# A change to a kernel

A Trainium2 kernel in Tile. Each change is traced through the code before it is run; then its result is given, and at the end why.

## The inputs

From the reference program:

~~~python
D_MODEL = 1024
BATCH = 1
SEQ = 1024
DEPTH = 1
SB_HEADS = 4
SB_HD = 128
SB_W = SB_HEADS * SB_HD
SB_BLOCK = 128
GDN_HEADS = 4
GDN_HD = 128
GDN_W = GDN_HEADS * GDN_HD
GDN_CONV = 4
GDN_CHUNK = 64
GLA_HEADS = 4
GLA_KD = 128
GLA_VD = 256
GLA_KW = GLA_HEADS * GLA_KD
GLA_VW = GLA_HEADS * GLA_VD
GLA_RANK = 16
GLA_TAU = 16.0
GLA_CHUNK = 64
N_BRANCH = 3
RMS_EPS = 1e-6
L2_EPS = 1e-6
IN_SPLITS = (SB_W, SB_W, SB_W, SB_W,
             GDN_W, GDN_W, GDN_W, GDN_W, GDN_HEADS, GDN_HEADS,
             GLA_KW, GLA_KW, GLA_VW, GLA_VW, GLA_RANK,
             N_BRANCH * D_MODEL)
N_IN = sum(IN_SPLITS)
kernel_name = "hybrid_sb_gdn_gla_adaln"
_drawn_inputs = setup_inputs
def setup_inputs(seed: int = 0) -> dict:
    key = jax.random.key(seed)
    ks = jax.random.split(key, 24)
    L, D = DEPTH, D_MODEL
    nrm = lambda k, shape, s: jax.random.normal(k, shape, jnp.float32) * s
    dt = jnp.exp(jax.random.uniform(ks[10], (L, GDN_HEADS), jnp.float32,
                                    minval=math.log(1e-3), maxval=math.log(1e-1)))
    return {
        "x": nrm(ks[0], (BATCH, SEQ, D), 1.0),
        "c": nrm(ks[1], (BATCH, D), 1.0),
        "ada_w": nrm(ks[2], (L, D, 3 * D), 0.5 * D ** -0.5),
        "ada_b": nrm(ks[3], (L, 3 * D), 0.02),
        "norm_g": 1.0 + nrm(ks[4], (L, D), 0.02),
        "w_in": nrm(ks[5], (L, D, N_IN), D ** -0.5),
        "sb_qnorm": 1.0 + nrm(ks[6], (L, SB_HD), 0.02),
        "sb_knorm": 1.0 + nrm(ks[7], (L, SB_HD), 0.02),
        "gdn_conv": nrm(ks[8], (L, GDN_CONV, 3 * GDN_W), GDN_CONV ** -0.5),
        "gdn_a_log": jnp.log(jax.random.uniform(ks[9], (L, GDN_HEADS), jnp.float32,
                                                minval=1.0, maxval=16.0)),
        "gdn_dt_bias": dt + jnp.log(-jnp.expm1(-dt)),
        "gdn_onorm": 1.0 + nrm(ks[11], (L, GDN_HD), 0.02),
        "gla_w2": nrm(ks[12], (L, GLA_RANK, GLA_KW), GLA_RANK ** -0.5),
        "gla_b": nrm(ks[13], (L, GLA_KW), 0.1),
        "gla_onorm": 1.0 + nrm(ks[14], (L, GLA_VD), 0.02),
        "merge_b": nrm(ks[15], (L, N_BRANCH * D), 0.1),
        "proj_sb": nrm(ks[16], (L, SB_W, D), SB_W ** -0.5),
        "proj_gdn": nrm(ks[17], (L, GDN_W, D), GDN_W ** -0.5),
        "proj_gla": nrm(ks[18], (L, GLA_VW, D), GLA_VW ** -0.5),
        "w_out": nrm(ks[19], (L, D, D), D ** -0.5),
    }
def setup_inputs(seed=0):
    import zlib
    import numpy as np
    out = dict(_drawn_inputs(seed))
    spreads = {}
    factors = {'ada_b': 3.805,
     'norm_g': 8.0,
     'sb_qnorm': 8.0,
     'sb_knorm': 8.0,
     'gdn_a_log': 3.799,
     'gdn_onorm': 8.0,
     'gla_b': 8.0,
     'gla_onorm': 8.0,
     'merge_b': 8.0}
    for name, (base, spread) in spreads.items():
        noise = np.random.default_rng([zlib.crc32(name.encode()), seed]).standard_normal(out[name].shape)
        drawn = base * np.exp(spread * noise) if base else spread * noise
        out[name] = __import__('jax').numpy.asarray(drawn.astype(out[name].dtype))
    for name, factor in factors.items():
        out[name] = (out[name] * factor).astype(out[name].dtype)
    return out
~~~

## The kernel

This version passes the check below. Parts that the changes do not touch are left out, as marked.

~~~python
import math
from contextlib import ExitStack
import numpy as np
import concourse.bass as bass
import concourse.bacc as bacc
import concourse.tile as tile
from concourse import mybir
from concourse._compat import with_exitstack
from concourse.bass_utils import run_bass_kernel_spmd
F32 = mybir.dt.float32
F32R = mybir.dt.float32r
BF16 = mybir.dt.bfloat16
AF = mybir.ActivationFunctionType
ALU = mybir.AluOpType
AX = mybir.AxisListType
P = 128
D = 1024
T = 1024
KT = D // P
HALF = 512
NH = 4
RANK = 16
CH = T // P
NEG = -1.0e30
EPS = 1e-6
EARLY = [(g, d) for g in (1, 0, 2) for d in range(KT)]
FILL = (5, 1, 4, 0, 0, 0, 0, 0, 0, 4)
PLAIN = (2, 2)
O_SQ, O_SK, O_SV, O_SZ = 0, 512, 1024, 1536
O_DQ, O_DK, O_DV, O_DZ = 2048, 2560, 3072, 3584
O_DB, O_DA = 4096, 4100
O_LQ, O_LK, O_LV, O_LZ, O_LR = 4104, 4616, 5128, 6152, 7176
O_MG = 7192
COLS = {}
for _name, _n in (("norm_g", 8), ("ada_b", 24), ("sb_qnorm", 1), ("sb_knorm", 1), ("conv", 48),
                  ("gdn_onorm", 1), ("gla_b", 4), ("gla_onorm", 2), ("merge_b", 24),
                  ("a_log", 1), ("dt_bias", 1)):
    COLS[_name] = sum(v[1] for v in COLS.values()), _n
NCOL = sum(v[1] for v in COLS.values())
CONST = {}
for _name, _n in (("ident", 128), ("strict", 128), ("inclT", 128), ("glam", 192), ("gdnm", 32), ("par", 2), ("blk", 4)):
    CONST[_name] = sum(v[1] for v in CONST.values()), _n
NCONST = sum(v[1] for v in CONST.values())
@with_exitstack
def kernel_body(ctx: ExitStack, tc: tile.TileContext, xT: bass.AP, c: bass.AP,
                             adaT: bass.AP, w_in: bass.AP, cols: bass.AP, consts: bass.AP,
                             gla_w2: bass.AP, proj_sb: bass.AP, proj_gdn: bass.AP,
                             proj_gla: bass.AP, w_out: bass.AP, outT: bass.AP):
    nc = tc.nc
    cp = ctx.enter_context(tc.tile_pool(name="cp", bufs=1))
    hp = ctx.enter_context(tc.tile_pool(name="hp", bufs=16))
    wp = ctx.enter_context(tc.tile_pool(name="wp", bufs=6))
    mp = ctx.enter_context(tc.tile_pool(name="mp", bufs=2))
    sp = ctx.enter_context(tc.tile_pool(name="sp", bufs=2))
    pa = ctx.enter_context(tc.tile_pool(name="pa", bufs=2, space=bass.MemoryType.PSUM))
    pl = ctx.enter_context(tc.tile_pool(name="pl", bufs=3, space=bass.MemoryType.PSUM))
    pt = ctx.enter_context(tc.tile_pool(name="pt", bufs=1, space=bass.MemoryType.PSUM))
    pm = ctx.enter_context(tc.tile_pool(name="pm", bufs=2, space=bass.MemoryType.PSUM))
    dp = ctx.enter_context(tc.tile_pool(name="dp", bufs=1, space=bass.MemoryType.DRAM))
    ctx.enter_context(tc.manual_schedule(engines={mybir.EngineType.PE}))
    ONE_MID = ("w0", "w2", "w3", "w4", "w5", "w7", "v5")
    def big(tag, w=1024, dt=F32):
        return mp.tile([P, w], dt, tag=tag, name=tag, bufs=3 if tag == "u5" else 2)
    def mid(tag, w=512, dt=F32):
        return sp.tile([P, w], dt, tag=tag, name=tag, bufs=1 if tag in ONE_MID else 3 if tag in ("c0", "c8", "c9") else 2)
    def bank(pool, tag, *shape):
        return pool.tile([P, *shape], F32, tag=tag, name=tag)
    clock = [0.0]
    tr_held = [0.0]
    def tr_free():
        while tr_held[0] > clock[0]:
            yield tr_held[0] - clock[0]
    def tr_hold(ns):
        tr_held[0] = clock[0] + ns
    def mm(out, lhsT, rhs, cost, **kw):
        clock[0] += cost
        return nc.tensor.matmul(out, lhsT=lhsT, rhs=rhs, **kw)
    col = cp.tile([P, NCOL], F32, name="col")
# ... lines 79 to 86 left out
    cst = cp.tile([P, NCONST], F32, name="cst")
    nc.scalar.dma_start(out=cst, in_=consts)
    def K(name):
        o, n = CONST[name]
        return cst[:, o:o + n]
    def C(name, i=0, n=1):
        o = COLS[name][0] + i
        return col[:, o:o + n]
    ident = K("ident")
    def pe_t(out, in_):
        clock[0] += 109
        k = in_.shape[0]
        nc.tensor.transpose(out=out, in_=in_, identity=ident[:k, :k])
    identb = cp.tile([P, P], BF16, name="identb")
    nc.vector.tensor_copy(out=identb, in_=ident)
    strictb = cp.tile([P, P], BF16, name="strictb")
    nc.vector.tensor_copy(out=strictb, in_=K("strict"))
    ones = cp.tile([P, P], F32, name="ones")
    nc.vector.memset(ones, 1.0)
    one_c = ones[:, 0:1]
    eps_c = cp.tile([P, 1], F32, name="eps_c")
    nc.vector.memset(eps_c, EPS)
    mhalf = cp.tile([P, 16], F32, name="mhalf")
    nc.vector.memset(mhalf, -0.5)
    zero_c = cp.tile([P, 1], F32, name="zero_c")
    nc.vector.memset(zero_c, 0.0)
    DA = slice(64, 64 + NH)
    DB = slice(32, 32 + NH)
    na = cp.tile([P, 1], F32, name="na")
    nc.scalar.activation(out=na[DA, :], in_=C("a_log")[DA, :], func=AF.Exp)
    c_row = big("u8")
    for hf in range(2):
        sl = slice(hf * HALF, (hf + 1) * HALF)
        ps = bank(pm, "mx", HALF)
        mm(ps, ones[0:1, :], crow[0:1, sl], 858, start=True, stop=True)
        nc.scalar.activation(out=c_row[:, sl], in_=ps, func=AF.Silu)
    def split(hi, lo, raw, scale=None):
        if scale is None:
            nc.scalar.copy(out=hi, in_=raw)
            nc.vector.tensor_sub(out=lo, in0=raw, in1=hi.bitcast(F32))
        else:
            nc.scalar.activation(out=hi, in_=raw, func=AF.Copy, scale=scale)
            nc.vector.scalar_tensor_tensor(out=lo, in0=raw, scalar=scale, in1=hi.bitcast(F32),
                                           op0=ALU.mult, op1=ALU.subtract)
    def raw_tile():
        return wp.tile([P, 4, P], F32, tag="raw", name="raw", bufs=8)
    def w_tile():
        return wp.tile([P, 2, 4, P], F32R, tag="w", name="w")
    def load_raw(src, k0):
        raw = raw_tile()
        nc.sync.dma_start(out=raw, in_=src[k0 * P:(k0 + 4) * P, :].rearrange("(k p) n -> p k n", p=P))
        return raw
    def load_half(hi, lo, src, k0):
        split(hi, lo, load_raw(src, k0))
    def load_w(src, kt=KT):
        ws = []
        for k0 in range(0, kt, 4):
            w = w_tile()
            load_half(w[:, 0], w[:, 1], src, k0)
            ws.append(w)
        return ws
    def load_tm(offs):
        whi, wlo = ([w_tile().rearrange("p a k n -> p (a k n)").rearrange("p (k n) -> p k n", k=4)
                     for _ in range(2)] for _ in range(2))
        for i, o in enumerate(offs):
            cs = slice(i * P, (i + 1) * P)
            for j in range(2):
                load_half(whi[j][:, :, cs], wlo[j][:, :, cs], w_in[:, o:o + P], 4 * j)
        return whi, wlo
    h_hi, h_lo = [], []
    def run_cm(w, evac, rhs=None, kt=KT, soon=None):
        r_hi, r_lo = rhs or (h_hi, h_lo)
        late = getattr(evac, "late", None)
        for hf in range(2):
            sl = slice(hf * HALF, (hf + 1) * HALF)
            ps = bank(pa, "acc", HALF)
            n = 0
            for k in range(kt):
                for a, r in ((0, r_hi), (0, r_lo), (1, r_hi)):
                    mm(ps, w[k // 4][:, a, k % 4, :], r[k][:, sl], 216, start=(n == 0),
                       stop=(n == 3 * kt - 1))
                    n += 1
                    if n == 18 and hf == 0 and late is not None:
                        late()
                    if n % 6 == 0 and n < 3 * kt:
                        yield
            evac(hf, sl, ps)
            if hf == 0 and soon is not None:
                for _ in range(3):
                    soon()
            yield
    def run_tm(w, evac):
        whi, wlo = w
        late = getattr(evac, "late", None)
        for t2 in range(CH // 2):
            ps = bank(pa, "acc", HALF)
            for j in range(2):
                ts = slice((2 * t2 + j) * P, (2 * t2 + j + 1) * P)
                n = 0
                for k in range(KT):
                    for r, b in ((h_hi, whi), (h_hi, wlo), (h_lo, whi)):
                        mm(ps[:, j * 256:(j + 1) * 256], r[k][:, ts], b[k // 4][:, k % 4, :], 109,
                           start=(n == 0), stop=(n == 3 * KT - 1))
                        n += 1
                        if n == 12 and j == 1 and late is not None:
# ... lines 192 to 196 left out
    def cm_in(o, evac):
        return (lambda: load_w(w_in[:, o:o + P])), (lambda w: run_cm(w, evac()))
    def tm_in(offs, evac):
        return (lambda: load_tm(offs)), (lambda w: run_tm(w, evac()))
    done = {}
    def dense(units):
        groups = [(g, name, reqs) for name, gs in units for g, reqs in gs]
        loaded = [groups[0][0][0]()]
        for i, ((_, run), name, reqs) in enumerate(groups):
            if i + 1 < len(groups):
                loaded.append(groups[i + 1][0][0]())
            while not all(r in done for r in reqs):
                yield "blocked"
            yield from run(loaded[i])
            loaded[i] = None
            if i + 1 == len(groups) or groups[i + 1][1] != name:
                done[name] = clock[0]
    def emit(tasks, filler):
        live, waiting = [], list(tasks)
        while live or waiting:
            for t in list(waiting):
                name, gen, reqs, lag = t
                if all(r in done for r in reqs):
                    ready = max([done[r] for r in reqs] + [0.0]) + lag
                    live.append([ready, len(tasks) - len(waiting), name, gen()])
                    waiting.remove(t)
            live.sort(key=lambda e: e[:2])
            if not live or live[0][0] > clock[0]:
                got = next(filler, "end")
                if got not in ("blocked", "end"):
                    continue
                assert live, [t[0] for t in waiting]
                clock[0] = max(clock[0], live[0][0])
            e = live[0]
            wait = next(e[3], None)
            if wait is None:
                live.remove(e)
                done[e[2]] = clock[0]
# ... lines 235 to 238 left out
    def copy_to(dst, **kw):
        def f(hf, sl, ps):
            if kw:
                nc.scalar.activation(out=dst[:, sl], in_=ps, func=AF.Copy, **kw)
            else:
                nc.scalar.copy(out=dst[:, sl], in_=ps)
        return f
    def rstd_cols(out, ss, n, inv):
        nc.vector.tensor_scalar(out=out, in0=ss, scalar1=inv, scalar2=EPS,
                                op0=ALU.mult, op1=ALU.add)
        nc.gpsimd.tensor_tensor(out=out, in0=out, in1=mhalf[:, 0:n], op=ALU.pow)
    def v3(ap, c=4):
        return ap.rearrange("p (c t) -> p c t", c=c)
    def colb(ap, n, w):
        return ap.unsqueeze(2).broadcast_to([P, n, w])
    mod = cp.tile([P, 24], F32, name="mod")
    def conditioning(j, t_w="u6", t_p="u3"):
        aw = big(t_w)
        nc.sync.dma_start(out=aw, in_=adaT[j * P:(j + 1) * P, :])
        junk = big(t_p)
        nc.vector.tensor_tensor_reduce(out=junk, in0=aw, in1=c_row, scale=1.0, scalar=0.0,
                                       op0=ALU.mult, op1=ALU.add, accum_out=mod[:, j:j + 1])
        nc.vector.tensor_add(out=mod[:, j:j + 1], in0=mod[:, j:j + 1], in1=C("ada_b", j))
    warm = cp.tile([P, 1], F32, name="warm")
# ... lines 263 to 285 left out
    amp = cp.tile([P, KT], F32, name="amp")
# ... lines 287 to 290 left out
    for k in range(KT):
        conditioning(k)
        conditioning(8 + k)
        raw = raw_tile()
# ... lines 295 to 304 left out
        hi = hp.tile([P, T], F32R, tag="h", name="h_hi")
        lo = hp.tile([P, T], F32R, tag="h", name="h_lo")
# ... lines 307 to 334 left out
    def conv_silu(r, i, h):
        t = big(f"u{1 + i}")
        j = 4 * (4 * i + h)
        nc.vector.tensor_scalar(out=t, in0=r[:, 0:T], scalar1=C("conv", j), scalar2=None,
                                op0=ALU.mult)
        for tap in range(1, 4):
            nc.vector.scalar_tensor_tensor(out=t, in0=r[:, tap:tap + T],
                                           scalar=C("conv", j + tap), in1=t,
                                           op0=ALU.mult, op1=ALU.add)
        return t
    def silu(*ts):
        for t in ts:
            nc.scalar.activation(out=t, in_=t, func=AF.Silu)
# ... lines 348 to 352 left out
            def fz(hf, sl, ps):
                cz(hf, sl, ps)
                if hf == 1:
                    silu(*st["qkv"], z)
# ... lines 357 to 360 left out
        def f(hf, sl, ps):
            cp_(hf, sl, ps)
            if hf == 1:
                st["qkv"][i] = conv_silu(r, i, h)
        return f
    def gdn_groups(st):
        h = st["h"]
        reqs = [[f"G.{kind}{h - 2}.1"] if h >= 2 else [] for kind in "vvss"]
        return [(cm_in(o + h * P, lambda i=i: gdn_evac(st, i)), r)
                for (i, o), r in zip(((0, O_DQ), (2, O_DV), (1, O_DK), (3, O_DZ)), reqs)]
    G = [{"h": h, "qkv": [None] * 3} for h in range(NH)]
# ... lines 372 to 378 left out
    raw = big("u7").rearrange("p (k n) -> p k n", k=KT)
# ... lines 380 to 385 left out
    lr_d = dp.tile([3 * RANK, T], F32, name="lr_d")
    w2_d = dp.tile([3 * RANK, HALF], F32, name="w2_d")
# ... lines 388 to 393 left out
    gam_d = dp.tile([NH, T], F32, name="gam_d")
# ... lines 395 to 397 left out
    def small_evac(hf, sl, ps):
        raw = mid("v0")
        nc.scalar.copy(out=raw[0:96, :], in_=ps[0:96, :])
        nc.gpsimd.tensor_copy(out=rows[DB, sl], in_=raw[DB, :])
        nc.gpsimd.tensor_scalar(out=gt[0][DA, sl], in0=raw[DA, :], scalar1=C("dt_bias")[DA, :],
                                scalar2=None, op0=ALU.add)
        parts = [mid("v3", dt=F32R)[0:RANK, :] for _ in range(2)]
        split(*parts, raw[0:RANK, :])
        for i, n in enumerate((0, 1, 0)):
            nc.sync.dma_start(out=lr_d[i * RANK:(i + 1) * RANK, sl], in_=parts[n].bitcast(F32))
# ... lines 408 to 422 left out
    beta_c = cp.tile([P, CH, NH], F32, name="beta_c")
    gam_c = cp.tile([P, CH, NH], F32, name="gam_c")
    gneg_c = cp.tile([P, CH, NH], F32, name="gneg_c")
    ncoef_c = cp.tile([P, CH, NH], F32, name="ncoef_c")
# ... lines 427 to 441 left out
    g_dram = {e: dp.tile([P, T], F32, name=f"g_dram{e[0]}_{e[1]}") for e in EARLY}
    y_dram = [dp.tile([P, T], F32, name=f"y_dram{i}") for i in range(16)]
    def gdn_prep(st, q):
# ... lines 445 to 451 left out
        A = st["A"][:, hs]
# ... lines 453 to 497 left out
        ad = dp.tile([4, 8 * 2064], F32, tag="ad", name="ad", bufs=2)
        nc.sync.dma_start(out=ad[:, 0:P * P].rearrange("c (i t) -> i c t", t=P), in_=A3)
        L = mid("w0", 256)
# ... lines 501 to 520 left out
        for src in (Xl, Zl):
            xd = dp.tile([32, 256], F32, tag="xd", name="xd", bufs=4)
            nc.sync.dma_start(out=xd, in_=src[0:32, :])
            m["lanes"].append(xd)
    def gdn_inv(st, q):
# ... lines 526 to 528 left out
        A = st["A"][:, hs]
        A3 = v3(A)
        XZ = mid("w2", 256)
# ... lines 532 to 548 left out
        def blocks(ps, lhsT, rhs):
            for ch in range(4):
                for b in range(4):
                    bs = slice(32 * b, 32 * b + 32)
                    ts = slice(32 * ch, 32 * ch + 32)
                    mm(ps[bs, ts], lhsT[bs, ts], rhs[bs, ts], 34, start=True, stop=True,
                       tile_position=(32 * b, 32 * b))
        w_ps = bank(pl, "lv", P)
        blocks(w_ps, As, Zc)
        W = mid("w4", P)
        nc.scalar.copy(out=W, in_=w_ps)
# ... lines 560 to 565 left out
        QK, Z = qz[:, 0:HALF], qz[:, HALF:]
# ... lines 567 to 580 left out
        W = mid("w4", P)
# ... lines 582 to 610 left out
        nc.scalar.copy(out=W2[0:64, :], in_=w_ps[0:64, :])
# ... lines 612 to 619 left out
    def gdn_vq(st, q):
# ... lines 621 to 625 left out
        QK = m["QK"]
# ... lines 627 to 666 left out
    def gdn_scan(st, q):
# ... lines 668 to 671 left out
        S = st.get("S")
        o_ps = bank(pm, "mx", 4, P)
        for i in range(4):
            ts = slice(i * P, (i + 1) * P)
            ch = 4 * q + i
            if S is None:
                R = Vb[:, ts]
            else:
                s_ps = bank(pm, "mx", P)
                mm(s_ps, kT[:, ts], S, 218, start=True, stop=True)
                R = mid("r0", P)
# ... lines 683 to 702 left out
            S = st.get("S")
# ... lines 704 to 711 left out
        ps = bank(pt, "tr", 4, P)
# ... lines 713 to 715 left out
        sl = slice(q * HALF, (q + 1) * HALF)
# ... lines 717 to 734 left out
    def gla_groups(st):
        h = st["h"]
        def q_evac():
            st["q"] = big("u1")
            return copy_to(st["q"], scale=P ** -0.5)
        def k_evac():
            st["k"] = big("u2")
            return copy_to(st["k"])
        def z_evac(e):
            z = big(f"u{3 + e}")
            st["z"].append(z)
            cz = copy_to(z)
            def f(hf, sl, ps):
                cz(hf, sl, ps)
                if e == hf == 1:
                    silu(*st["z"])
            return f
        def v_evac():
            st["v"] = [(big(t, dt=F32R), big(t, dt=F32R)) for t in ("u7", "u8")]
            def f(t2, ps):
                o = (t2 % 2) * HALF
                split(*(t[:, o:o + HALF] for t in st["v"][t2 // 2]), ps)
            return f
# ... lines 758 to 770 left out
        sl = slice(q * HALF, (q + 1) * HALF)
# ... lines 772 to 780 left out
        ps = bank(pt, "tr", HALF)
# ... lines 782 to 794 left out
    def gla_prep(st, q):
        h = st["h"]
        sl = slice(q * HALF, (q + 1) * HALF)
# ... lines 798 to 800 left out
        def small(li, lhs, rhs):
            for i in range(4):
                for b in range(4):
                    t0 = i * P + 32 * b
                    mm(lvl[i // 2][32 * b:32 * b + 32, i % 2, li, :], lhs[:, t0:t0 + 32],
                       rhs[:, t0:t0 + 32], 34, start=True, stop=True,
                       tile_position=(0, 32 * b))
# ... lines 808 to 811 left out
        for li, s in enumerate((64, 32, 16, 8, 4, 2, 1)):
            def v4(ap):
                return ap.rearrange("p (g two u) -> p g two u", two=2, u=s)
            f = mid("v1")
# ... lines 816 to 881 left out
        nc.scalar.copy(out=a3[0:64, :, 64:128], in_=off[0:64, :, 64:128])
        nc.scalar.copy(out=a3[0:32, :, 32:64], in_=off[0:32, :, 32:64])
        nc.scalar.copy(out=a3[64:96, :, 96:128], in_=off[64:96, :, 96:128])
# ... lines 885 to 889 left out
        ps = bank(pt, "tr", 4, P)
# ... lines 891 to 894 left out
    def gla_scan(st, q):
        h = st["h"]
        qe, kdT, att, egl = st[q]
        outs = []
        def mm3(out, lhsT, rhs, start=True, stop=True):
            for n, (a, b) in enumerate(((0, 0), (0, 1), (1, 0))):
                mm(out, lhsT[a], rhs[b], 109, start=start and n == 0, stop=stop and n == 2)
        for i in range(4):
# ... lines 903 to 908 left out
            S = st.get("S")
# ... lines 910 to 947 left out
    def sb_groups(st):
        h = st["h"]
        def v_evac():
            sb_v[h // 2] = [big("u7"), big("u8")]
            def f(t2, ps):
                o = (t2 % 2) * HALF
                nc.scalar.copy(out=sb_v[h // 2][t2 // 2][:, o:o + HALF], in_=ps)
            return f
        def qk_evac():
            st["q"] = big("u1", dt=F32R), big("u0", 1032, F32R)
            st["k"] = big("u2", dt=F32R), big("u3", dt=F32R)
            pend = []
            def tail(t2, n):
                tr_hold(2750)
                tr = bank(pt, "tr", 2, 2, P)
                for i in range(4):
                    pe_t(tr[:, i % 2, i // 2, :], n[:, i * P:(i + 1) * P])
                ts = slice(t2 * 256, (t2 + 1) * 256)
                for e, (n, g) in enumerate((("q", "sb_qnorm"), ("k", "sb_knorm"))):
                    split(*(t[:, ts] for t in st[n]), tr[:, e].rearrange("p c t -> p (c t)"), C(g))
            def f(t2, ps):
                p4 = v3(ps)
                ss = mid("c2", 4)
# ... lines 971 to 979 left out
                pend.append((t2, n))
            def late():
                if pend:
                    tail(*pend.pop())
            f.late = st["late"] = late
            return f
        def z_evac():
            z = st["z"] = big("u4")
            def f(hf, sl, ps):
                nc.scalar.activation(out=z[:, sl], in_=ps, func=AF.Sigmoid)
                nc.vector.tensor_mul(out=z[:, sl], in0=z[:, sl], in1=ps)
            f.late = st["late"]
            return f
# ... lines 993 to 996 left out
        gs = [(tm_in([O_SQ + h * P, O_SK + h * P], qk_evac), rq), (cm_in(O_SZ + h * P, z_evac), rz)]
# ... lines 998 to 1000 left out
    def sb_mix(st):
# ... lines 1002 to 1027 left out
        for qb in range(CH):
# ... lines 1029 to 1047 left out
            for b0, nb, wT in wTs:
                for i in range(nb):
                    kb = b0 + i
                    v0 = (kb % 4) * 256 + (h % 2) * P
                    v = sb_v[h // 2][kb // 4][:, v0:v0 + P]
                    mm(o_ps[:, qb % 4, :], v, wT[:, i * P:(i + 1) * P], 218,
                       start=(kb == 0), stop=(kb == qb))
# ... lines 1055 to 1062 left out
    def early_part():
        if ahead:
            ahead[0]()
    def gate(gi, d):
        def evac():
            pend = []
            def f(hf, sl, ps):
                g = mid("v0")
                nc.scalar.activation(out=g, in_=ps, func=AF.Identity,
                                     bias=C("merge_b", gi * 8 + d))
                pend.append((sl, g))
                if hf == 1:
                    for sl, g in pend:
                        nc.scalar.activation(out=g, in_=g, func=AF.Sigmoid)
                        nc.sync.dma_start(out=g_dram[gi, d][:, sl], in_=g)
            return f
        o = O_MG + gi * D + d * P
        return (lambda: load_w(w_in[:, o:o + P])), (lambda w: run_cm(w, evac(), soon=early_part))
    HS = [slice(hf * HALF, (hf + 1) * HALF) for hf in range(2)]
    def fetch_gate(gi, d, tags):
        gs = [mid(t) for t in tags]
        for g, sl in zip(gs, HS):
            nc.sync.dma_start(out=g, in_=g_dram[gi, d][:, sl])
        return gs
    PRODUCTS = ("11", "s1", "s2", "s4", "s3", "12", "22")
    UNITS = ("b11", "t1", "t2", "b22", "t3", "b21", "t4")
    def strassen(src1, src2, rhs, prepare, read, before=None):
        def load():
            a = {}
            for key, k0, src in (("11", 0, src1), ("21", 0, src2), ("22", 4, src2), ("12", 4, src1)):
                a[key] = load_raw(src, k0)
            ws = []
            ahead.append(lambda: ws.append(part(a, len(ws))))
            return a, ws, prepare()
        def part(a, i):
            key = PRODUCTS[i]
            if key == "s1":
                a["s1"] = raw_tile()
                nc.vector.tensor_add(out=a["s1"], in0=a["21"], in1=a["22"])
            elif key == "s2":
                a["s2"] = raw_tile()
                nc.vector.tensor_sub(out=a["s2"], in0=a["s1"], in1=a["11"])
            elif key == "s4":
                nc.vector.tensor_sub(out=a["s2"], in0=a["12"], in1=a["s2"])
                a["s4"] = a["s2"]
            elif key == "s3":
                nc.vector.tensor_sub(out=a["21"], in0=a["11"], in1=a["21"])
                a["s3"] = a["21"]
            w = w_tile()
            split(w[:, 0], w[:, 1], a[key])
            return w
        def run(loaded):
            a, ws, context = loaded
            ahead.pop(0)
            while len(ws) < 3:
                ws.append(part(a, len(ws)))
            X, W = bank(pa, "acc", HALF), bank(pa, "acc", HALF)
            for i, unit in enumerate(UNITS):
                if before is not None:
                    before(i)
                if i + 3 < 7:
                    ws.append(part(a, i + 3))
                else:
                    early_part()
                ps = X if i in (0, 2, 4, 6) else W
                first, last = i in (0, 1, 5), i in (3, 5, 6)
                n = 0
                for p in range(4):
                    for v, r in ((0, 0), (0, 1), (1, 0)):
                        mm(ps, ws[i][:, v, p, :], rhs[p][unit][r], 216,
                           start=(first and n == 0), stop=(last and n == 11),
                           skip_group_check=True)
                        n += 1
                    if p == 1:
                        yield
                read(i, ps, context)
                yield
        return load, run
    def unit_tile(tag, dt=F32R):
        if tag == "h":
            return hp.tile([P, T], dt, tag="h", name="unit")
        return mp.tile([P, 1032 if tag == "u0" else T], dt, tag=tag, name=tag,
                       bufs=3 if tag == "u5" else 2)[:, 0:T]
    def new_unit(tag):
        u = unit_tile(tag)
        return u[:, 0:HALF], u[:, HALF:]
    def load_unit(tag, src):
        hi, lo = new_unit(tag)
        raw = lo.bitcast(F32)
        nc.sync.dma_start(out=raw, in_=src)
        nc.scalar.copy(out=hi, in_=raw)
        nc.vector.tensor_sub(out=lo, in0=raw, in1=hi.bitcast(F32))
        return hi, lo
    t_dram = {(n, p): {t: dp.tile([P, HALF], F32, name=f"{n}{t}_{p}") for t in ("t1", "t2", "t3", "t4")}
              for n in "hy" for p in range(4)}
    def differences(n, p, get):
        def flat():
            return raw_tile().rearrange("p k n -> p (k n)")
        def sub(out, a, b, t):
            nc.gpsimd.tensor_sub(out=out, in0=a, in1=b)
            nc.sync.dma_start(out=t_dram[n, p][t], in_=out)
        b12, b11 = get(flat(), 0, 1), get(flat(), 0, 0)
        sub(b11, b12, b11, "t1")
        b22 = get(flat(), 1, 1)
        sub(b12, b22, b12, "t3")
        sub(b22, b22, b11, "t2")
        b21 = get(flat(), 1, 0)
        sub(b21, b21, b22, "t4")
        return
        yield
    def h_differences(p):
        def get(out, i, j):
            k, sl = p + 4 * i, HS[j]
            nc.gpsimd.tensor_add(out=out, in0=h_hi[k][:, sl].bitcast(F32),
                                 in1=h_lo[k][:, sl].bitcast(F32))
            return out
        return differences("h", p, get)
    def y_differences(p):
        def get(out, i, j):
            nc.sync.dma_start(out=out, in_=y_dram[8 + p + 4 * i][:, HS[j]])
            return out
        return differences("y", p, get)
    h_c, gla_c, out_c = {}, {}, {}
    H_TAGS = {"t1": ("u7", "u7", "u8", "u8"), "t2": ("u0", "u0", "u1", "u1"),
              "t3": ("u2", "u2", "u3", "u3"), "t4": ("u4", "u4", "u6", "u6")}
    def h_operands():
        for p in range(4):
            h_c[p] = {name: (h_hi[k][:, sl], h_lo[k][:, sl])
                      for name, k, sl in (("b11", p, HS[0]), ("b21", p + 4, HS[0]),
                                          ("b22", p + 4, HS[1]))}
        for t in ("t1", "t2", "t3", "t4"):
            for p in range(4):
                h_c[p][t] = load_unit(H_TAGS[t][p], t_dram["h", p][t])
    def gate_pair(e1, e2):
        cols_ = [w_in[:, O_MG + gi * D + d * P:O_MG + gi * D + (d + 1) * P] for gi, d in (e1, e2)]
        def read(i, ps, c):
            if i < 3:
                r = c[i] = mid(("v2", "v3", "v1")[i])
                nc.scalar.copy(out=r, in_=ps)
                return
            b = {3: (0, 1), 4: (1, 1), 5: (0, 0), 6: (1, 0)}[i]
            if i < 6:
                g = r = c[{3: 2, 4: 1, 5: 0}[i]]
                nc.vector.tensor_add(out=r, in0=r, in1=ps)
            else:
                r, g = ps, mid("v0")
            gi, d = (e1, e2)[b[0]]
            nc.scalar.activation(out=g, in_=r, func=AF.Sigmoid, bias=C("merge_b", gi * 8 + d))
            nc.sync.dma_start(out=g_dram[gi, d][:, HS[b[1]]], in_=g)
        return strassen(*cols_, h_c, dict, read)
    merged = {}
    def block(p, i, j):
        return merged[p + 4 * i][:, HS[j]]
    GLA_TAGS = {"b11": ("u7", "u7", "u8", "u8"), "t1": ("u0", "u0", "u1", "u1"),
                "t2": ("u2", "u2", "u3", "u3"), "b22": ("u4", "u4", "u6", "u6"),
                "t3": ("u5", "u5", "u5", "h"), "b21": ("h",) * 4, "t4": ("h",) * 4}
    MERGED_TAGS = ("h", "h", "h", "h", "h", "h", "h", "u7")
    OUT_TAGS = [("h",) * 7, ("h", "h", "u5", "u5", "u5", "u8", "u8"),
                ("u0", "u0", "u1", "u1", "u2", "u2", "u7"),
                ("h", "h", "h", "h", "u3", "u3", "u4")]
    def gla_operands(names):
        for name in names:
            for p in range(4):
                if name[0] == "t":
                    src = t_dram["y", p][name]
                else:
                    src = y_dram[8 + p + 4 * (name[1] == "2")][:, HS[name[2] == "2"]]
                c = gla_c.setdefault(p, {})
                if name not in c and (GLA_TAGS[name][p] != "h") == (names is FIRST_UNITS):
                    c[name] = load_unit(GLA_TAGS[name][p], src)
    FIRST_UNITS = ("b11", "t1", "t2", "b22", "t3")
    def gla_pair(p):
        def read(i, ps, c):
            if i == 0:
                c["g"] = [fetch_gate(2, d, ("v0", "v1")) for d in (p, p + 4)]
                for d in (p, p + 4):
                    merged[d] = unit_tile(MERGED_TAGS[d], F32)
            if i < 3:
                r = c[i] = mid("v3" if i == 1 else "v2")
                nc.scalar.copy(out=r, in_=ps)
                return
            b = {3: (0, 1), 4: (1, 1), 5: (0, 0), 6: (1, 0)}[i]
            if i < 6:
                r = c[{3: 2, 4: 1, 5: 0}[i]]
                nc.vector.tensor_add(out=r, in0=r, in1=ps)
            else:
                r = ps
            nc.vector.tensor_mul(out=block(p, *b), in0=c["g"][b[0]][b[1]], in1=r)
        return strassen(*(proj_gla[:, d * P:(d + 1) * P] for d in (p, p + 4)), gla_c, dict, read)
    ys = {}
    Y_TAGS = {4: ("u8", "u0", "u1", "u2"), 0: ("u3", "u4", "u6", "h")}
    def load_y(yi):
        hi, lo = [], []
        for k, tag in enumerate(Y_TAGS[yi]):
            a, b = unit_tile(tag), unit_tile(tag)
            raw = b.bitcast(F32)
            nc.sync.dma_start(out=raw, in_=y_dram[yi + k])
            nc.scalar.copy(out=a, in_=raw)
            nc.vector.tensor_sub(out=b, in0=raw, in1=a.bitcast(F32))
            hi.append(a)
            lo.append(b)
        return hi, lo
    def proj_group(gi, proj, yi, d):
        def load():
            return load_w(proj[:, d * P:(d + 1) * P], 4)
        def run(w):
            if yi not in ys:
                ys[yi] = load_y(yi)
            g = fetch_gate(gi, d, ("v0", "v1"))
            def evac(hf, sl, ps):
                t = mid("v4")
                nc.vector.tensor_mul(out=t, in0=g[hf], in1=ps)
                add = nc.gpsimd if gi == 0 and d < 6 else nc.vector
                add.tensor_add(out=merged[d][:, sl], in0=merged[d][:, sl], in1=t)
            yield from run_cm(w, evac, ys[yi], 4, soon=early_part)
            if gi == 0 and d >= 4:
                out_operands(d - 4)
        return load, run
    def out_operands(p):
        tags = iter(OUT_TAGS[p])
        b11, b12, b21, b22 = (block(p, i, j) for i in range(2) for j in range(2))
        t1, t2 = mid("v2"), mid("v3")
        out_c[p] = {}
        def put(name, src):
            hi, lo = out_c[p][name] = new_unit(next(tags))
            split(hi, lo, src)
        put("b11", b11)
        nc.vector.tensor_sub(out=t1, in0=b12, in1=b11)
        put("t1", t1)
        nc.vector.tensor_sub(out=t2, in0=b22, in1=t1)
        put("t2", t2)
        put("b22", b22)
        nc.vector.tensor_sub(out=b12, in0=b22, in1=b12)
        nc.vector.tensor_sub(out=t2, in0=b21, in1=t2)
        put("t3", b12)
        put("b21", b21)
        put("t4", t2)
    def out_pair(p):
        ds = (p, p + 4)
        def prepare():
            xr = [[mid("v0"), mid("v1")], [mid("v2"), mid("v3")]]
            for d, row in zip(ds, xr):
                for x, sl in zip(row, HS):
                    nc.sync.dma_start(out=x, in_=xT[d * P:(d + 1) * P, sl])
            return xr
        def read(i, ps, xr):
            b = {0: (0, 0), 1: (1, 1), 2: (0, 1), 3: (0, 1), 4: (1, 1), 5: (0, 0), 6: (1, 0)}[i]
            x, d = xr[b[0]][b[1]], ds[b[0]]
            w = HALF // 2 if p == 3 and i == 6 else HALF
            for t0 in range(0, HALF, w):
                ts = slice(t0, t0 + w)
                nc.vector.scalar_tensor_tensor(out=x[:, ts], in0=ps[:, ts],
                                               scalar=mod[:, 16 + d:17 + d], in1=x[:, ts],
                                               op0=ALU.mult, op1=ALU.add)
                if i >= 3:
                    t1 = b[1] * HALF + t0
                    nc.sync.dma_start(out=outT[d * P:(d + 1) * P, t1:t1 + w], in_=x[:, ts])
        return strassen(*(w_out[:, d * P:(d + 1) * P] for d in ds), out_c, prepare, read)
    def after(fn, group):
        load, run = group
        def with_fn(w):
            fn()
            yield from run(w)
        return load, with_fn
    def final_groups():
        late = EARLY[sum(FILL):]
        plain = [gate(*e) for e in late[:PLAIN[0] + PLAIN[1]]]
        pairs = late[sum(PLAIN):]
        assert len(pairs) % 2 == 0
        gs = [after(h_operands, plain[0])] + plain[1:PLAIN[0]]
        gs += [gate_pair(*pairs[i:i + 2]) for i in range(0, len(pairs), 2)]
        gs += [after(lambda: gla_operands(FIRST_UNITS), plain[PLAIN[0]])] + plain[PLAIN[0] + 1:]
        gs += [after(lambda: gla_operands(("t3", "b21", "t4")), gla_pair(0))]
        gs += [gla_pair(p) for p in range(1, 4)]
        order = [d for p in range(4) for d in (p, p + 4)]
        gs += [proj_group(1, proj_gdn, 4, d) for d in order]
        gs += [proj_group(0, proj_sb, 0, d) for d in order]
        gs += [out_pair(p) for p in range(4)]
        return [(g, ["S.m3"]) for g in gs]
    L = [{"h": h, "z": []} for h in range(NH)]
    SB = [{"h": h} for h in range(NH)]
    def gate_cond():
        for j in range(16, 24):
            conditioning(j, "u6", "u5")
        return
        yield
    done["D.G0"] = clock[0]
    tasks = [("gates", gates, [], 0), ("cond", gate_cond, ["gates"], 1000)]
    halves = [(h, q) for h in range(NH) for q in range(2)]
    def prev(n, k, kind):
        return [f"{kind}{halves[n - k][0]}.{halves[n - k][1]}"] if n >= k else []
    for n, (h, q) in enumerate(halves):
        g, key = G[h], f"{h}.{q}"
        tasks.append((f"G.a{key}", lambda g=g, q=q: gdn_prep(g, q),
                      ["gates", "cond", f"D.G{h}"] + prev(n, 1, "G.a") + prev(n, 3, "G.s"), 3000))
        tasks.append((f"G.b{key}", lambda g=g, q=q: gdn_inv(g, q),
                      [f"G.a{key}"] + prev(n, 1, "G.b") + prev(n, 2, "G.s"),
                      22000 if n else 30000))
        tasks.append((f"G.v{key}", lambda g=g, q=q: gdn_vq(g, q),
                      [f"G.b{key}"] + prev(n, 1, "G.v") + prev(n, 2, "G.s"), 0))
        tasks.append((f"G.s{key}", lambda g=g, q=q: gdn_scan(g, q),
                      [f"G.v{key}"] + prev(n, 1, "G.s"), 1050))
    for n, (h, q) in enumerate(halves):
        g, key = L[h], f"{h}.{q}"
        tasks.append((f"L.w{key}", lambda g=g, q=q: gla_decay(g, q),
                      [f"D.Lq{h}"] + prev(n, 1, "L.w")
                      + (prev(n, 2, "L.s") if n >= 2 else [f"G.s3.{n}", "G.v3.1"]), 400))
        tasks.append((f"L.p{key}", lambda g=g, q=q: gla_prep(g, q),
                      [f"L.w{key}"] + prev(n, 1, "L.p"), 7300))
        tasks.append((f"L.s{key}", lambda g=g, q=q: gla_scan(g, q),
                      [f"L.p{key}", f"D.Lz{h}", f"D.Lv{h}"] + prev(n, 1, "L.s"), 2500))
    for h in range(NH):
        tasks.append((f"S.m{h}", lambda g=SB[h]: sb_mix(g),
                      [f"D.S{h}"] + ([f"S.m{h - 1}"] if h else ["L.s3.1"]), 1200))
    for p in range(4):
        tasks.append((f"T.h{p}", lambda p=p: h_differences(p), [f"D.Lv{p}"], 0))
        tasks.append((f"T.y{p}", lambda p=p: y_differences(p), ["L.s3.1", f"D.S{min(p, 2)}"], 0))
    used = iter(EARLY[:sum(FILL)])
    def fill(n):
        return [("early", [(gate(*next(used)), []) for _ in range(n)])]
    S = [(f"D.S{h}", sb_groups(SB[h])) for h in range(NH)]
    emit(tasks, dense([("D.G1", gdn_groups(G[1]))] + fill(FILL[0])
                      + [("D.G2", gdn_groups(G[2]))] + fill(FILL[1])
                      + [("D.G3", gdn_groups(G[3]))] + fill(FILL[2])
                      + [u for h in range(NH)
                         for u in gla_groups(L[h]) + fill(FILL[3 + h])]
                      + S[0:1] + fill(FILL[7]) + S[1:3] + fill(FILL[8]) + S[3:] + fill(FILL[9])
                      + [("final", final_groups())]))
def _constants():
# ... lines 1392 to 1397 left out
    def level(s, first, second):
        return (first // (2 * s) == second // (2 * s)) & (first % (2 * s) < s) & (second % (2 * s) >= s)
# ... lines 1400 to 1404 left out
def _columns(a):
    def tiles(v):
        return v.reshape(-1, P).T
    def rows(v):
        r = np.zeros((P, 1), v.dtype)
        r[64:64 + NH, 0] = v
        return r
    parts = {"norm_g": tiles(a["norm_g"][0]), "ada_b": tiles(a["ada_b"][0]),
             "sb_qnorm": tiles(a["sb_qnorm"][0]), "sb_knorm": tiles(a["sb_knorm"][0]),
             "conv": a["gdn_conv"][0].reshape(4, 12, P).transpose(2, 1, 0).reshape(P, 48),
             "gdn_onorm": tiles(a["gdn_onorm"][0]), "gla_b": tiles(a["gla_b"][0]),
             "gla_onorm": tiles(a["gla_onorm"][0]), "merge_b": tiles(a["merge_b"][0]),
             "a_log": rows(a["gdn_a_log"][0]), "dt_bias": rows(a["gdn_dt_bias"][0])}
    return np.concatenate([parts[n] for n in COLS], axis=1)
def kernel(**inputs):
    a = {n: np.asarray(v) for n, v in inputs.items()}
    feeds = {"xT": a["x"][0].T, "c": a["c"], "adaT": a["ada_w"][0].T, "w_in": a["w_in"][0],
             "cols": _columns(a), "consts": _constants(), "gla_w2": a["gla_w2"][0],
             "proj_sb": a["proj_sb"][0], "proj_gdn": a["proj_gdn"][0],
             "proj_gla": a["proj_gla"][0], "w_out": a["w_out"][0]}
    nc = bacc.Bacc("TRN2", target_bir_lowering=False, num_devices=1,
                   dynamic_dma_scratch_size=1024)
    arrays, args = {}, []
    for name, v in feeds.items():
        v = np.ascontiguousarray(v)
        arrays[f"in_{name}"] = v
        args.append(nc.dram_tensor(f"in_{name}", v.shape, mybir.dt.from_np(v.dtype),
                                   kind="ExternalInput").ap())
    args.append(nc.dram_tensor("out_0", (D, T), F32, kind="ExternalOutput").ap())
# ... lines 1434 to 1438 left out
~~~

## The check

Each version is built for the chip and then run in the instruction-level simulator with its race detector on. The run must end, and the outputs must be finite and agree with the reference within bounds. A version can fail by a data race, a semaphore race, a deadlock, NaN or inf, wrong values, a read of memory that it has not written, or a refusal by the build. The simulator fills memory that was never written with NaN and refuses most reads of bytes that still belong to an earlier tile. Tile gives a tile its slot at its first write; tiles of one tag take their slots in the order in which the code first writes them, while other ready work may be reordered; a deadlock over slots is found when the kernel is built. The race detector takes semaphore waits and drains, with what follows from them, as order. Queue order serves between TensorE's matmuls and transposes, except in the row-tile case below; on another engine it does not order a compute instruction's write after an earlier compute instruction's read, whatever the distance. It also counts as data races, when nothing orders them, two engines on one PSUM bank and 32-partition quadrant, reads included; two matmuls from different row tiles of one tiling mode into one bank and quadrant; and two Pool instructions in which different Q7 cores both read or both write the same 16 partitions, the cores being counted from each operand's start partition. A wait on an engine's compute instruction covers its earlier compute instructions. Most reads of SBUF or PSUM bytes last written under another tensor's name are refused, padding included.

## Change 1, to the kernel above

~~~diff
--- before.py
+++ after.py
@@ -24,8 +24,7 @@
 NEG = -1.0e30
 EPS = 1e-6
 EARLY = [(g, d) for g in (1, 0, 2) for d in range(KT)]
-FILL = (5, 1, 4, 0, 0, 0, 0, 0, 0, 4)
-PLAIN = (2, 2)
+FILL = (5, 1, 4, 0, 0, 0, 2, 1, 1, 4)
 O_SQ, O_SK, O_SV, O_SZ = 0, 512, 1024, 1536
 O_DQ, O_DK, O_DV, O_DZ = 2048, 2560, 3072, 3584
 O_DB, O_DA = 4096, 4100
@@ -128,6 +127,12 @@
             nc.scalar.activation(out=hi, in_=raw, func=AF.Copy, scale=scale)
             nc.vector.scalar_tensor_tensor(out=lo, in0=raw, scalar=scale, in1=hi.bitcast(F32),
                                            op0=ALU.mult, op1=ALU.subtract)
+    def split_dma(hi, lo, raw):
+        nc.scalar.copy(out=hi, in_=raw)
+        nc.scalar.activation(out=lo, in_=hi.bitcast(F32), func=AF.Copy, scale=-1.0)
+        nc.gpsimd.dma_start(out=lo, in_=raw, accum_op=ALU.add)
+    def flat(t):
+        return t.rearrange("p k n -> p (k n)")
     def raw_tile():
         return wp.tile([P, 4, P], F32, tag="raw", name="raw", bufs=8)
     def w_tile():
@@ -138,11 +143,14 @@
         return raw
     def load_half(hi, lo, src, k0):
         split(hi, lo, load_raw(src, k0))
-    def load_w(src, kt=KT):
+    def load_w(src, kt=KT, by_dma=False):
         ws = []
         for k0 in range(0, kt, 4):
             w = w_tile()
-            load_half(w[:, 0], w[:, 1], src, k0)
+            if by_dma:
+                split_dma(flat(w[:, 0]), flat(w[:, 1]), flat(load_raw(src, k0)))
+            else:
+                load_half(w[:, 0], w[:, 1], src, k0)
             ws.append(w)
         return ws
     def load_tm(offs):
@@ -1086,7 +1094,7 @@
         return gs
     PRODUCTS = ("11", "s1", "s2", "s4", "s3", "12", "22")
     UNITS = ("b11", "t1", "t2", "b22", "t3", "b21", "t4")
-    def strassen(src1, src2, rhs, prepare, read, before=None):
+    def strassen(src1, src2, rhs, prepare, read, by_dma=False):
         def load():
             a = {}
             for key, k0, src in (("11", 0, src1), ("21", 0, src2), ("22", 4, src2), ("12", 4, src1)):
@@ -1109,7 +1117,10 @@
                 nc.vector.tensor_sub(out=a["21"], in0=a["11"], in1=a["21"])
                 a["s3"] = a["21"]
             w = w_tile()
-            split(w[:, 0], w[:, 1], a[key])
+            if by_dma:
+                split_dma(flat(w[:, 0]), flat(w[:, 1]), flat(a[key]))
+            else:
+                split(w[:, 0], w[:, 1], a[key])
             return w
         def run(loaded):
             a, ws, context = loaded
@@ -1118,8 +1129,6 @@
                 ws.append(part(a, len(ws)))
             X, W = bank(pa, "acc", HALF), bank(pa, "acc", HALF)
             for i, unit in enumerate(UNITS):
-                if before is not None:
-                    before(i)
                 if i + 3 < 7:
                     ws.append(part(a, i + 3))
                 else:
@@ -1154,62 +1163,26 @@
         nc.vector.tensor_sub(out=lo, in0=raw, in1=hi.bitcast(F32))
         return hi, lo
     t_dram = {(n, p): {t: dp.tile([P, HALF], F32, name=f"{n}{t}_{p}") for t in ("t1", "t2", "t3", "t4")}
-              for n in "hy" for p in range(4)}
+              for n in "y" for p in range(4)}
     def differences(n, p, get):
-        def flat():
-            return raw_tile().rearrange("p k n -> p (k n)")
         def sub(out, a, b, t):
-            nc.gpsimd.tensor_sub(out=out, in0=a, in1=b)
+            nc.vector.tensor_sub(out=out, in0=a, in1=b)
             nc.sync.dma_start(out=t_dram[n, p][t], in_=out)
-        b12, b11 = get(flat(), 0, 1), get(flat(), 0, 0)
+        b12, b11 = get(flat(raw_tile()), 0, 1), get(flat(raw_tile()), 0, 0)
         sub(b11, b12, b11, "t1")
-        b22 = get(flat(), 1, 1)
+        b22 = get(flat(raw_tile()), 1, 1)
         sub(b12, b22, b12, "t3")
         sub(b22, b22, b11, "t2")
-        b21 = get(flat(), 1, 0)
+        b21 = get(flat(raw_tile()), 1, 0)
         sub(b21, b21, b22, "t4")
         return
         yield
-    def h_differences(p):
-        def get(out, i, j):
-            k, sl = p + 4 * i, HS[j]
-            nc.gpsimd.tensor_add(out=out, in0=h_hi[k][:, sl].bitcast(F32),
-                                 in1=h_lo[k][:, sl].bitcast(F32))
-            return out
-        return differences("h", p, get)
     def y_differences(p):
         def get(out, i, j):
             nc.sync.dma_start(out=out, in_=y_dram[8 + p + 4 * i][:, HS[j]])
             return out
         return differences("y", p, get)
-    h_c, gla_c, out_c = {}, {}, {}
-    H_TAGS = {"t1": ("u7", "u7", "u8", "u8"), "t2": ("u0", "u0", "u1", "u1"),
-              "t3": ("u2", "u2", "u3", "u3"), "t4": ("u4", "u4", "u6", "u6")}
-    def h_operands():
-        for p in range(4):
-            h_c[p] = {name: (h_hi[k][:, sl], h_lo[k][:, sl])
-                      for name, k, sl in (("b11", p, HS[0]), ("b21", p + 4, HS[0]),
-                                          ("b22", p + 4, HS[1]))}
-        for t in ("t1", "t2", "t3", "t4"):
-            for p in range(4):
-                h_c[p][t] = load_unit(H_TAGS[t][p], t_dram["h", p][t])
-    def gate_pair(e1, e2):
-        cols_ = [w_in[:, O_MG + gi * D + d * P:O_MG + gi * D + (d + 1) * P] for gi, d in (e1, e2)]
-        def read(i, ps, c):
-            if i < 3:
-                r = c[i] = mid(("v2", "v3", "v1")[i])
-                nc.scalar.copy(out=r, in_=ps)
-                return
-            b = {3: (0, 1), 4: (1, 1), 5: (0, 0), 6: (1, 0)}[i]
-            if i < 6:
-                g = r = c[{3: 2, 4: 1, 5: 0}[i]]
-                nc.vector.tensor_add(out=r, in0=r, in1=ps)
-            else:
-                r, g = ps, mid("v0")
-            gi, d = (e1, e2)[b[0]]
-            nc.scalar.activation(out=g, in_=r, func=AF.Sigmoid, bias=C("merge_b", gi * 8 + d))
-            nc.sync.dma_start(out=g_dram[gi, d][:, HS[b[1]]], in_=g)
-        return strassen(*cols_, h_c, dict, read)
+    gla_c, out_c = {}, {}
     merged = {}
     def block(p, i, j):
         return merged[p + 4 * i][:, HS[j]]
@@ -1264,7 +1237,7 @@
         return hi, lo
     def proj_group(gi, proj, yi, d):
         def load():
-            return load_w(proj[:, d * P:(d + 1) * P], 4)
+            return load_w(proj[:, d * P:(d + 1) * P], 4, True)
         def run(w):
             if yi not in ys:
                 ys[yi] = load_y(yi)
@@ -1272,31 +1245,37 @@
             def evac(hf, sl, ps):
                 t = mid("v4")
                 nc.vector.tensor_mul(out=t, in0=g[hf], in1=ps)
-                add = nc.gpsimd if gi == 0 and d < 6 else nc.vector
-                add.tensor_add(out=merged[d][:, sl], in0=merged[d][:, sl], in1=t)
+                nc.vector.tensor_add(out=merged[d][:, sl], in0=merged[d][:, sl], in1=t)
+                for piece in pieces[:2]:
+                    piece()
+                del pieces[:2]
             yield from run_cm(w, evac, ys[yi], 4, soon=early_part)
             if gi == 0 and d >= 4:
                 out_operands(d - 4)
+            if gi == 0 and d == KT - 1:
+                for piece in pieces:
+                    piece()
         return load, run
+    pieces = []
     def out_operands(p):
         tags = iter(OUT_TAGS[p])
         b11, b12, b21, b22 = (block(p, i, j) for i in range(2) for j in range(2))
-        t1, t2 = mid("v2"), mid("v3")
+        t = {}
         out_c[p] = {}
         def put(name, src):
             hi, lo = out_c[p][name] = new_unit(next(tags))
-            split(hi, lo, src)
-        put("b11", b11)
-        nc.vector.tensor_sub(out=t1, in0=b12, in1=b11)
-        put("t1", t1)
-        nc.vector.tensor_sub(out=t2, in0=b22, in1=t1)
-        put("t2", t2)
-        put("b22", b22)
-        nc.vector.tensor_sub(out=b12, in0=b22, in1=b12)
-        nc.vector.tensor_sub(out=t2, in0=b21, in1=t2)
-        put("t3", b12)
-        put("b21", b21)
-        put("t4", t2)
+            split_dma(hi, lo, src)
+        def form(name, tag, a, b):
+            def piece():
+                src = t[name] = mid(tag)
+                nc.vector.tensor_sub(out=src, in0=a() if callable(a) else a,
+                                     in1=b() if callable(b) else b)
+                put(name, src)
+            return piece
+        pieces.extend([lambda: put("b11", b11), form("t1", "v2", b12, b11),
+                       form("t2", "v3", b22, lambda: t["t1"]), lambda: put("b22", b22),
+                       form("t3", "v2", b22, b12), lambda: put("b21", b21),
+                       form("t4", "v3", b21, lambda: t["t2"])])
     def out_pair(p):
         ds = (p, p + 4)
         def prepare():
@@ -1317,7 +1296,7 @@
                 if i >= 3:
                     t1 = b[1] * HALF + t0
                     nc.sync.dma_start(out=outT[d * P:(d + 1) * P, t1:t1 + w], in_=x[:, ts])
-        return strassen(*(w_out[:, d * P:(d + 1) * P] for d in ds), out_c, prepare, read)
+        return strassen(*(w_out[:, d * P:(d + 1) * P] for d in ds), out_c, prepare, read, True)
     def after(fn, group):
         load, run = group
         def with_fn(w):
@@ -1325,13 +1304,8 @@
             yield from run(w)
         return load, with_fn
     def final_groups():
-        late = EARLY[sum(FILL):]
-        plain = [gate(*e) for e in late[:PLAIN[0] + PLAIN[1]]]
-        pairs = late[sum(PLAIN):]
-        assert len(pairs) % 2 == 0
-        gs = [after(h_operands, plain[0])] + plain[1:PLAIN[0]]
-        gs += [gate_pair(*pairs[i:i + 2]) for i in range(0, len(pairs), 2)]
-        gs += [after(lambda: gla_operands(FIRST_UNITS), plain[PLAIN[0]])] + plain[PLAIN[0] + 1:]
+        gs = [gate(*e) for e in EARLY[sum(FILL):]]
+        gs[0] = after(lambda: gla_operands(FIRST_UNITS), gs[0])
         gs += [after(lambda: gla_operands(("t3", "b21", "t4")), gla_pair(0))]
         gs += [gla_pair(p) for p in range(1, 4)]
         order = [d for p in range(4) for d in (p, p + 4)]
@@ -1375,7 +1349,6 @@
         tasks.append((f"S.m{h}", lambda g=SB[h]: sb_mix(g),
                       [f"D.S{h}"] + ([f"S.m{h - 1}"] if h else ["L.s3.1"]), 1200))
     for p in range(4):
-        tasks.append((f"T.h{p}", lambda p=p: h_differences(p), [f"D.Lv{p}"], 0))
         tasks.append((f"T.y{p}", lambda p=p: y_differences(p), ["L.s3.1", f"D.S{min(p, 2)}"], 0))
     used = iter(EARLY[:sum(FILL)])
     def fill(n):
@@ -1423,7 +1396,7 @@
              "proj_sb": a["proj_sb"][0], "proj_gdn": a["proj_gdn"][0],
              "proj_gla": a["proj_gla"][0], "w_out": a["w_out"][0]}
     nc = bacc.Bacc("TRN2", target_bir_lowering=False, num_devices=1,
-                   dynamic_dma_scratch_size=1024)
+                   dynamic_dma_scratch_size=4096)
     arrays, args = {}, []
     for name, v in feeds.items():
         v = np.ascontiguousarray(v)
~~~

### Trace

1. The diff, hunk by hunk.
- `FILL` becomes (5,1,4,0,0,0,2,1,1,4); `PLAIN` goes.
- New `split_dma` (ScalarE copy, ScalarE negated copy, accumulating DMA from GpSimd) and a shared `flat`.
- `load_w` gets `by_dma`; `strassen` loses `before` and gets `by_dma`.
- `differences` subtracts on VectorE; the "h" half of `t_dram`, `h_differences`, `h_operands` and `gate_pair` go.
- `proj_group` uses the DMA split, and its `evac` runs two `pieces` each time; leftovers run after the last group.
- `out_operands` becomes seven deferred pieces on tags "v2" and "v3", no longer in place.
- `out_pair` uses the DMA split.
- `final_groups` starts with plain gates; the `T.h` tasks go; the DMA scratch grows from 1024 to 4096.

2. Gate coverage. sum(FILL) = 5+1+4+2+1+1+4 = 18, so `used` gives 18 gates and `EARLY[18:]` gives 6, all of branch 2. 18+6 = 24 = 3 × 8. Every `g_dram` is written. `gs[0]` exists for `after`. No gate is lost.

3. Does anything still read `h_c` or the "h" DRAM tiles? `h_operands` and `gate_pair` were their readers and are gone; `final_groups` no longer names them. Of `t_dram`, `gla_operands` reads only `t_dram["y", p]`. Those are written by `T.y`, whose requirements `L.s3.1` and `D.S0..2` come before the final groups' `S.m3`. The dropped names close cleanly on the printed lines; part of `emit` is left out.

4. `split_dma` arithmetic: hi = round(raw); lo = -hi, exact because hi is already rounded; then lo += raw gives raw - hi. That is the old value. Shapes: `w[:, 0]` is [P,4,P], flattened to [P,512]; raw flattens to [P,512]. In `put`, hi, lo and src are all [P,512]. They match.

5. Is the DMA form legal? The Trainium skill's DMA page gives accumulate and cast to GpSimd-issued DMAs only, and says a float32r destination always casts; this one is issued from `nc.gpsimd`. Its warning about accumulates is that another access to the same bytes must wait for the semaphore. The DMA writes the tile the ScalarE wrote and reads the tile `raw`, both tracked tiles, so Tile adds the waits. No other accumulate hits those bytes. Whether the builder takes accumulate together with cast is not something a printed line decides.

6. The in-place parts in `strassen.part`: "s4" rewrites `a["s2"]` while the DMA of "s2" may still read it. It is the same tile, so the write waits for the DMA. "s3" rewrites `a["21"]`, whose only earlier reader is the "s1" add. Raw tiles are four plus s1 and s2 = 6 of 8. Closed.

7. `y_differences` on VectorE: four raw tiles, b12, b11, b22, b21. t1 goes into b11, t3 into b12, t2 = b22 - t1 into b22, t4 = b21 - t2 into b21. Right values, and 4 of 8 slots.

8. Piece schedule. The order of d is 0,4,1,5,2,6,3,7. `out_operands(0)` comes after d=4 and adds 7 pieces. Group d=1 has two evacs and takes 4; d=5 takes 2 and then 1. The same holds for p=1 over d=2 and d=6, and for p=2 over d=3 and d=7. For p=3 all 7 run after d=7. Lists empty before each extend, so no piece is skipped.

9. Do piece values stay right? The old code set b12 = b22 - b12 in place; nothing after it needed b12. New "t3" goes to a fresh tile with the same difference. "t4" = b21 - t2 as before. The lambdas take `t` from their own call. `merged` slots live longer, which is consistent with the reads. Tags in `OUT_TAGS[p]` are drawn in the order b11,t1,t2,b22,t3,b21,t4, as before. Values close.

10. Slots of "v2" and "v3": `mid` gives bufs=2, since neither is in `ONE_MID` nor in ("c0","c8","c9"). First trip, p=0. In d=1: t1 takes v2, t2 takes v3. In d=5: t3 takes v2's other slot, t4 takes v3's other slot while it reads t2. Two v3 slots are needed at once, and two are there, provided no other v3 holder is alive. Earlier holders from `gla_pair` are read out by then. p=0 closes, and p=1 (d=2, d=6) likewise.

11. Is another "v3" alive for p=2? `dense` runs `loaded.append(groups[i + 1][0][0]())` before `yield from run(loaded[i])`. When group i is `proj_group(0, ..., 7)`, group i+1 is `out_pair(0)`. Its `load` calls `prepare()`, which makes `xr = [[mid("v0"), mid("v1")], [mid("v2"), mid("v3")]]` and writes all four by DMA. So the v3 tile of `xr` is first written before the pieces of d=7. It is xr[1][1], read and rewritten by `read` at i=1 and i=4 of out_pair(0), thus alive until that group runs.

12. First writes of "v3" in order:
- t2(p=1), t4(p=1)
- t2(p=2), in d=3: takes the slot of t2(p=1)
- xr[1][1], in the load before d=7: takes the slot of t4(p=1), once its split DMA is done
- t4(p=2), in the second evac of d=7: needs a slot.
The two holders are t2(p=2) and xr[1][1]. The writing instruction is `tensor_sub(out=src, in0=b21, in1=t["t2"])`, so t2(p=2) is released only after this very instruction reads it. xr[1][1] is released only after out_pair(0) has read at i=4.

13. Can out_pair(0) run first? Its unit matmuls take `rhs[p][unit]` for p = 0..3, and for unit "t4" and all of p=3 they need operands made after t4(p=2). Its `read` at i=4 uses t3 of all four p; t3(p=3) is traced after t4(p=2). Reordering of ready work does not help: t3(p=3) depends on block (1,1), merged in d=7, which may be ready, but t2(p=3) is a "v3" tile whose first write follows t4(p=2) by tag order. And i=4 reads bank X, which in units 0, 2 and 4 sums the b11, t2 and t3 products, so t2(p=3) is required. The circle is closed: t4(p=2) waits for a slot that only itself or a successor can free.

14. Did the earlier form avoid this? It had `nc.vector.tensor_sub(out=t2, in0=b21, in1=t2)`: one "v3" tile per call beside `xr`, 2 of 2. The new form needs t2, t4 and xr, 3 of 2. "v2" at the same place: t1(p=2) is finished after t2(p=2) and its split, so t3(p=2) gets that slot beside xr[1][0]; no circle there.

15. Scratch of 4096 adds 3072 bytes per partition; the SBUF total cannot be formed from the printed lines. This stays a small risk of refusal, as does the accumulate with a cast.

16. Weighing: the slot cycle on "v3" holds for every schedule, since the first writes of a tag follow code order. The forecast is that the build finds a deadlock at t4 of p=2, before any run. The rival is an earlier builder refusal of `split_dma` or of space, which no printed line supports.

Verdict before the run: it deadlocks (chance of passing: 4 in 100).

### Result

The version deadlocked.

~~~text
DeadlockException: Deadlock detected!
Tile v3_14884 (needed by I-14885, InstTensorTensor from kernel.py::1271) is waiting for a slot of tag 'v3' (without tag= or offset=, a tile's tag is its name) of pool 'sp' (bufs=2); all of that tag's slots are held by v3_14796, v3_14817.
Tile v0_15081 (needed by I-15085, InstDMACopy from kernel.py::1285) is waiting for a slot of tag 'v0' (without tag= or offset=, a tile's tag is its name) of pool 'sp' (bufs=2); all of that tag's slots are held by v0_14814, v0_14934.
Tile v1_15082 (needed by I-15086, InstDMACopy from kernel.py::1285) is waiting for a slot of tag 'v1' (without tag= or offset=, a tile's tag is its name) of pool 'sp' (bufs=2); all of that tag's slots are held by v1_14815, v1_14935.
Tile v2_14910 (needed by I-14911, InstTensorTensor from kernel.py::1271) is waiting for a slot of tag 'v2' (without tag= or offset=, a tile's tag is its name) of pool 'sp' (bufs=2); all of that tag's slots are held by v2_14816, v2_14894.
Tile w_15035 (needed by I-15036, InstTensorCopy from kernel.py::131) is waiting for a slot of tag 'w' (without tag= or offset=, a tile's tag is its name) of pool 'wp' (bufs=6); all of that tag's slots are held by w_14864, w_14945, w_14963, w_14980, w_14997, w_15015.
Tile raw_15079 (needed by I-15080, InstDMACopy from kernel.py::142) is waiting for a slot of tag 'raw' (without tag= or offset=, a tile's tag is its name) of pool 'wp' (bufs=8); all of that tag's slots are held by raw_14928, raw_14930, raw_14932, raw_15033, raw_15053, raw_15073, raw_15075, raw_15077.
If the tiles on a line above must be live at the same time, raise bufs= for their tag or give some of them another tag.
  line 1407, in kernel: with tile.TileContext(nc) as tc:
~~~

## Trying a fix

Step 12 found this: v3_14884 is t4 of p=2, v3_14796 is its input t2, and v3_14817 is xr[1][1] of out_pair(0), with tag v3 at bufs=2. The other lines follow from it. t4 of p=3 would stick likewise; another tag for t4 cures both.

~~~diff
--- before.py
+++ after.py
@@ -1276,5 +1276,5 @@
                        form("t2", "v3", b22, lambda: t["t1"]), lambda: put("b22", b22),
                        form("t3", "v2", b22, b12), lambda: put("b21", b21),
-                       form("t4", "v3", b21, lambda: t["t2"])])
+                       form("t4", "v4", b21, lambda: t["t2"])])
     def out_pair(p):
         ds = (p, p + 4)
~~~

Tag v3 then carries only one t2 beside xr[1][1]. Tag v4 already has two slots of this width, and its other printed holders end at the add into merged, so t4 waits on nothing later and no bytes are added. The h, u7 and raw counts close on printed lines. What stays open is whatever the deadlock hid: the accumulating DMA into float32r, and the 4096 scratch against the SBUF total. Chance of passing: 76 in 100.

The patched version passed the check.

The run confirms that moving t4 off "v3" clears the deadlock, and with it the waits on the other tags. It also shows that the accumulating DMA and the 4096 scratch are accepted. The try's sentence that t4 of p=3 would stick likewise is wrong. It would wait for xr[1][1] too, but that tile's last use is the `read` at i=4 of out_pair(0). That read needs only units up to "t3", whose operands, those of p=3 included, are all made without t4 of p=3. So it is a wait that ends, and the only circle is at t4 of p=2. The patched version was not run on a chip. The patch cures the fault and keeps the whole change. It gives up some freedom on "v4", where a later `evac` may wait for t4's DMA. By the same count, subtracting in place on t2 would be another mend; it was not run.

## Why change 1 failed

The case turns on the stated Tile rule: tiles of one tag are first written in code order. A tile that is written while another of its tag is read needs a slot of its own, and a prefetched load can already hold the other one.

Before the change, `nc.vector.tensor_sub(out=t2, in0=b21, in1=t2)` kept one "v3" tile beside `xr`.

On a chip. The build stops while the instructions are being ordered, so no program exists and nothing reaches a chip.

The trace in hindsight. Steps 12 and 13 decided it: step 12 orders the first writes of "v3" and step 13 closes both ways out. Step 14's count, three tiles for two slots against two before, recounts correctly.

The patched version's pass settles the doubts of steps 5 and 15 for the build and simulator: the accumulating DMA into a float32r tile is accepted, and `dynamic_dma_scratch_size=4096` fits. Step 14 looks at "v2" for p=2; the "v2" wait in the message is at p=3 and is a consequence of the "v3" cycle. Step 3 rests partly on left-out lines of `emit`.

To carry over. When an in-place update becomes a fresh tile of the same tag and the work is deferred, list that tag's first writes in code order, prefetched loads of the next group included, and count the tiles alive at each against `bufs`. A count above `bufs` is only a wait where some holder can be released without the waiting tile. It is a deadlock where every holder's last use needs the waiting tile or one that is first written after it.
